# A change to a kernel

A Trainium2 kernel in raw Bass. Each change is traced through the code before it is run; then its result is given, and at the end why.

## The inputs

From the reference program:

~~~python
D_MODEL = 1024
BATCH = 1
SEQ = 256
DEPTH = 2
HEAD_DIM = 64
N_MIXERS = 4
N_HEADS = D_MODEL // (N_MIXERS * HEAD_DIM)
W_A = N_HEADS * HEAD_DIM
W_B = N_HEADS * HEAD_DIM
W_C = N_HEADS * HEAD_DIM
W_D = N_HEADS * HEAD_DIM
D_MIX = W_A + W_B + W_C + W_D
IN_COLS = 3 * W_A + 2 * W_B + 3 * W_C + 3 * W_D
MOBA_BLOCK = 256
MOBA_TOPK = 3
MOBA_Q_CHUNK = 32
SGU_CHUNK = 128
CONV_WIDTH = 3
DILATED_PATTERNS = ((128, 1), (512, 4), (2048, 16))
D_FF = 2816
N_EXPERTS = 8
TOP_K = 2
MOE_BLOCK = 256
N_DENSE = (DEPTH + 1) // 2
N_MOE = DEPTH // 2
RMS_EPS = 1e-6
LN_EPS = 1e-5
ATTN_SCALE = HEAD_DIM ** -0.5
kernel_name = 'hybrid_moba_sgu_conv_dilated_moe_block'
_drawn_inputs = setup_inputs
def setup_inputs(seed: int = 0) -> dict:
    key = jax.random.key(seed)
    ks = jax.random.split(key, 18)
    def nrm(k, shape, scale):
        return jax.random.normal(k, shape, jnp.float32) * scale
    return {
        'x': nrm(ks[0], (BATCH, SEQ, D_MODEL), 1.0),
        'g_mix': 1.0 + nrm(ks[1], (DEPTH, D_MODEL), 0.02),
        'w_in': nrm(ks[2], (DEPTH, D_MODEL, IN_COLS), D_MODEL ** -0.5),
        'sgu_ln_g': 1.0 + nrm(ks[3], (DEPTH, W_B), 0.02),
        'sgu_w': nrm(ks[4], (DEPTH, N_HEADS, SGU_CHUNK, SGU_CHUNK), SGU_CHUNK ** -0.5),
        'sgu_b': nrm(ks[5], (DEPTH, N_HEADS, SGU_CHUNK), 0.02),
        'conv_w': nrm(ks[6], (DEPTH, CONV_WIDTH, W_C), CONV_WIDTH ** -0.5),
        'w_out': nrm(ks[7], (DEPTH, D_MIX, D_MODEL), D_MIX ** -0.5),
        'g_ffn': 1.0 + nrm(ks[8], (DEPTH, D_MODEL), 0.02),
        'dense_w_gate': nrm(ks[9], (N_DENSE, D_MODEL, D_FF), D_MODEL ** -0.5),
        'dense_w_up': nrm(ks[10], (N_DENSE, D_MODEL, D_FF), D_MODEL ** -0.5),
        'dense_w_down': nrm(ks[11], (N_DENSE, D_FF, D_MODEL), D_FF ** -0.5),
        'router_w': nrm(ks[12], (N_MOE, D_MODEL, N_EXPERTS), D_MODEL ** -0.5),
        'moe_w_gate': nrm(ks[13], (N_MOE, N_EXPERTS, D_MODEL, D_FF), D_MODEL ** -0.5),
        'moe_w_up': nrm(ks[14], (N_MOE, N_EXPERTS, D_MODEL, D_FF), D_MODEL ** -0.5),
        'moe_w_down': nrm(ks[15], (N_MOE, N_EXPERTS, D_FF, D_MODEL), D_FF ** -0.5),
        'g_final': 1.0 + nrm(ks[16], (D_MODEL,), 0.02),
    }
def setup_inputs(seed=0):
    import zlib
    import numpy as np
    out = dict(_drawn_inputs(seed))
    spreads = {}
    factors = {'sgu_ln_g': 3.694, 'sgu_b': 3.52, 'g_final': 2.862}
    for name, (base, spread) in spreads.items():
        noise = np.random.default_rng([zlib.crc32(name.encode()), seed]).standard_normal(out[name].shape)
        drawn = base * np.exp(spread * noise) if base else spread * noise
        out[name] = __import__('jax').numpy.asarray(drawn.astype(out[name].dtype))
    for name, factor in factors.items():
        out[name] = (out[name] * factor).astype(out[name].dtype)
    return out
~~~

## The kernel

This version passes the check below. Parts that the changes do not touch are left out, as marked.

~~~python
from contextlib import ExitStack
import concourse.bass as bass
from concourse import mybir
P = 128
TOK = 256
T = TOK // P
D = 1024
KD = D // P
F = 2816
GC = F // 4
HC = GC // 2
UE = 4 * GC
NE = 8
H, DH = 4, 64
W = H * DH
RING = 3
FH = F // 2 // P
C_E, C_IOTA, C_MA, C_MD, C_U, C_ONE, C_CAUS, C_TIE = 0, 258, 386, 642, 898, 1026, 1154, 1282
C_ALL = C_TIE + 64
U_IN, U_OUT, U_DENSE, U_MOE = (0, 39), (11, 50), 15, 54
ORDER = (0, 1, 8, 9, 4, 3, 6, 7, 2, 10, 5)
# ... lines 22 to 29 stand in the diff
PASS_USES = 4 + (NE - 1) * T_USES + T_USES_LAST
T_BANK = (4, 5) * 3 + (4, 5, 0, 1, 2, 3)
def flat_pieces(uu, quarters=11, total=4 * FH):
    q0, out = quarters * uu, []
# ... lines 34 to 39 left out
def build(nc, x, g_mix, w_in, sgu_ln_g, sgu_w, sgu_b, conv_w, w_out, g_ffn, dense_w_gate, dense_w_up, dense_w_down,
          router_w, moe_w_gate, moe_w_up, moe_w_down, g_final, consts, out):
    f32, f32r, i32 = mybir.dt.float32, mybir.dt.float32r, mybir.dt.int32
    ALU, ACT, AX = mybir.AluOpType, mybir.ActivationFunctionType, mybir.AxisListType
    ctx = ExitStack()
    with ctx:
        def sb(name, shape, dt=f32, stack=ctx):
            return stack.enter_context(nc.sbuf_tensor(name, shape, dt))
# ... lines 48 to 52 left out
        xs = sb("xs", [P, T, D])
        hThi = sb("hThi", [P, KD, TOK], f32r)
        hTlo = sb("hTlo", [P, KD, TOK], f32r)
        gain = sb("gain", [P, D])
        cst = sb("cst", [P, C_ALL])
        sgb = sb("sgb", [P, H])
        small = sb("small", [P, 64])
# ... lines 60 to 65 left out
        wr = sb("wr", [P, KD, NE])
        mixer_stack = ExitStack()
        z = sb("z", [P, T, F], stack=mixer_stack)
        ymix = sb("ymix", [P, T, D], stack=mixer_stack)
# ... lines 70 to 88 left out
        sel = sb("sel", [P, T, P], f32r)
        selT = sb("selT", [P, T, P], f32r)
        raw3 = sb("raw3", [P, UE])
        xg_ffn = act_b[:, 0:T * D].rearrange("p (t d) -> p t d", t=T)
        acts = [a[:].rearrange("p (t n) -> p t n", t=T) for a in (act_b, act2)]
        y_hi, y_lo = hThi[:, :, P:TOK], hTlo[:, :, P:TOK]
        aTf = z[:, 0, 0:KD * TOK].rearrange("p (k n) -> p k n", k=KD)
        ps = ctx.enter_context(nc.psum_tensor("ps", [P, 8, 512], f32))
        ident = cst[:, C_E + 2:C_E + 2 + P]
        iota = cst[:, C_IOTA:C_IOTA + P]
        upper = cst[:, C_U:C_U + P]
        ones = cst[:, C_ONE:C_ONE + P]
# ... lines 101 to 103 left out
        unit_used = sem("unit_used")
        x_in, cst_in, gain_in, wr_in = sem("x_in"), sem("cst_in"), sem("gain_in"), sem("wr_in")
        mixc_in, sgw_in = sem("mixc_in"), sem("sgw_in")
        ss_ready, v_ready, sd_ready, rs_ready = sem("ss_ready"), sem("v_ready"), sem("sd_ready"), sem("rs_ready")
        xg_ready, warm = sem("xg_ready"), sem("warm")
        tp_filled, tp_hi, tp_lo = sem("tp_filled"), sem("tp_hi"), sem("tp_lo")
# ... lines 110 to 116 left out
        pT_filled, pT_ready, o_filled, y_ready = sem("pT_filled"), sem("pT_ready"), sem("o_filled"), sem("y_ready")
        x_ready = sem("x_ready")
        d_silu, d_mul, d_tf, d_thi, d_tlo, d_added = (sem("d_silu"), sem("d_mul"), sem("d_tf"), sem("d_thi"),
                                                      sem("d_tlo"), sem("d_added"))
        h_split, hTf_ready, lg_filled, lg_ready = sem("h_split"), sem("hTf_ready"), sem("lg_filled"), sem("lg_ready")
        ex_in, ex_ready, msk_ready, rk_filled, cnt_ready = (sem("ex_in"), sem("ex_ready"), sem("msk_ready"),
                                                            sem("rk_filled"), sem("cnt_ready"))
# ... lines 124 to 132 left out
        f_step = sem("f_step")
        slot_moved = sem("slot_moved")
        def raw_slot(n):
            m = n - U_MOE
# ... lines 137 to 147 stand in the diff
        def _(sp):
# ... lines 149 to 164 stand in the diff
                dst = raw[:, s, 0:rows * width].rearrange("p (k n) -> p k n", k=rows)
                sp.dma_start(dst, v).then_inc(raw_in[s], 16)
            def mixer_constants(l):
                if l:
                    sp.wait_ge(y_ready, l * 7)
                sp.dma_start(convb[:], conv_w[l].partition_broadcast(P)).then_inc(mixc_in, 16)
                sp.dma_start(lngb[:], sgu_ln_g[l].partition_broadcast(P)).then_inc(mixc_in, 16)
                sp.dma_start(sgb[:], sgu_b[l].rearrange("g t -> t g"), allow_slow_non_contiguous=True).then_inc(mixc_in, 16)
            def mixer_sgu(l):
                sp.dma_start(sgw[:], sgu_w[l].rearrange("g t s -> t g s")).then_inc(sgw_in, 16)
# ... lines 175 to 190 left out
            for i, (kind, half, g) in enumerate(DENSE):
                if kind == "d":
                    rows = slice(half * FH * P, (half + 1) * FH * P)
                    column_load(U_DENSE + i, dense_w_down[0][rows], FH, g * 256, 256)
                else:
                    w = {"g": dense_w_gate, "u": dense_w_up}[kind][0]
                    column_load(U_DENSE + i, w, KD, half * 2 * GC + g * HC, HC)
                if i == 4:
                    mixer_constants(1)
                    mixer_sgu(1)
                if i == 8:
                    gain_load(g_mix[1], 2)
# ... lines 203 to 215 stand in the diff
                for i in range(8):
                    src = flat[:, one(e), i // 4, (i % 4) * UE:(i % 4 + 1) * UE].rearrange("p e n -> p (e n)")
                    load(base + 16 + i, src, off=off)
# ... lines 219 to 225 stand in the diff
            with sp.If(most > P):
                with sp.Fori(0, NE) as e2:
                    moe_loads(U_MOE + NE * U_EXPERT, e2 * U_EXPERT, e2)
            for t in range(T):
                sp.wait_ge(f_out, t + 1)
                sp.dma_start(out_t[:, t, :], xs[:, t, :]).then_inc(out_done, 16)
            sp.wait_ge(out_done, 16 * T)
        @block.scalar
        def _(act):
            def split(n, off=0, rounds=0):
                s, (rs, slot, count) = n % RING, raw_slot(n)
                act.wait_ge(raw_in[rs], 16 * count + rounds * 16)
                if n >= RING:
                    act.wait_ge(unit_used, off + (n - RING + 1))
                nc.scalar.activation(whi[:, s, :], slot, ACT.Copy).then_inc(hi_ready, 1)
            def split_w(n, width):
                s = n % RING
                act.wait_ge(raw_in[s], 16 * (n // RING + 1))
                if n >= RING:
                    act.wait_ge(unit_used, n - RING + 1)
# ... lines 246 to 272 stand in the diff
                        act.wait_ge(rs_ready, 2 * l + 1)
                    for t in range(T):
                        nc.scalar.activation(z[:, t, ORDER[m] * W:(ORDER[m] + 1) * W], ps[:, m % 2, t * W:(t + 1) * W],
                                             ACT.Copy, scale=small[:, 6 + t:7 + t]).then_inc(z_ready, 1)
                    if i in (5, 7):
                        a = (i - 5) // 2
                        act.wait_ge(qk_filled, 2 * l + a + 1)
                        nc.scalar.activation(qkT[:, a, :, :].rearrange("p b n -> p (b n)"),
                                             ps[:, 2:4, :].rearrange("p b n -> p (b n)"),
                                             ACT.Copy).then_inc(qk_ready, 1)
# ... lines 283 to 286 left out
                    if i == 9:
                        act.wait_ge(ln_var, l + 1)
                        nc.scalar.activation(small[:, 10:12], small[:, 8:10], ACT.Sqrt).then_inc(ln_sd, 1)
# ... lines 290 to 297 left out
                    if i == 10:
                        act.wait_ge(sgT_filled, l + 1)
                        nc.scalar.activation(sgw[:].rearrange("p g t -> p (g t)"), ps[:, 2, :], ACT.Copy).then_inc(sgT_ready, 1)
                    if i in (11, 12):
                        for j in range(3):
# ... lines 303 to 309 stand in the diff
                    split(U_OUT[l] + 4 + j)
            def dense():
                for i in range(3, 26):
                    n = U_DENSE + i
                    split_w(n, KD * 256 if i >= 24 else UE)
                    kind, half, g = DENSE[i - 3]
                    if kind == "g":
                        act.wait_ge(unit_used, n - 2)
                        if i == 3:
                            act.wait_ge(rs_ready, 2)
                        for t in range(T):
                            nc.scalar.activation(acts[half][:, t, g * HC:(g + 1) * HC], ps[:, t, 0:HC], ACT.Silu,
                                                 scale=small[:, 6 + t:7 + t]).then_inc(d_silu, 1)
                    uses = {12: (0, 1), 13: (2, 3), 14: (4, 5), 22: range(6, 12)}.get(i, ())
                    for u in uses:
                        t, j = divmod(u % 6, 3)
                        m = min(4, FH - 4 * j)
                        act.wait_ge(d_tf, u + 1)
# ... lines 328 to 349 stand in the diff
            act.wait_ge(ex_in, 1)
            nc.scalar.activation(rt[:, 5, :, :], rt[:, 4, :, :], ACT.Exp).then_inc(ex_ready, 1)
            split(U_MOE + 2)
            def gather_copy(use, use_off, part):
                b = use % 2
                act.wait_ge(t_filled[b], use_off + (use // 2 + 1))
                dst = (hThi, hTlo)[part // 2][:, 4 * (part % 2):4 * (part % 2) + 4, 0:P]
                nc.scalar.activation(dst, ps[:, 6 + b, :].rearrange("p (k n) -> p k n", k=4),
                                     ACT.Copy).then_inc(t_freed[b], 1)
            def expert(base, off, rounds, uses, use_off, eo, last):
                use = uses
                for i in range(5, 29):
# ... lines 362 to 375 left out
                    for j in {12: (0,), 13: (1,), 14: (2,), 20: (3, 4), 21: (5,)}.get(i, ()):
                        half, jj = divmod(j, 3)
                        m, b = min(4, FH - 4 * jj), use % 2
                        act.wait_ge(t_filled[b], use_off + (use // 2 + 1))
                        c0 = (half * FH + 4 * jj) * P
# ... lines 381 to 414 left out
        def _(dve):
            steps = [0]
            def link(ins):
                steps[0] += 1
                ins.then_inc(dve_step, 1)
                dve.wait_ge(dve_step, steps[0])
            def split(n, off=0, width=UE):
                s, (_, slot, _) = n % RING, raw_slot(n)
                dve.wait_ge(hi_ready, off + (n + 1))
                nc.vector.tensor_tensor(wlo[:, s, 0:width], slot[:, 0:width], whi[:, s, 0:width].bitcast(f32),
                                        ALU.subtract).then_inc(lo_ready, 1)
            def inverse_root(v, sd, r, t1, step, done=None):
                step(nc.vector.reciprocal(r, sd))
                step(nc.vector.tensor_tensor(t1, r, r, ALU.mult))
                step(nc.vector.scalar_tensor_tensor(t1, t1, -0.5, v, ALU.mult, ALU.mult))
                last = nc.vector.scalar_tensor_tensor(r, t1, 1.5, r, ALU.add, ALU.mult)
                if done is None:
# ... lines 432 to 463 stand in the diff
            def per_head(ap):
                return ap.rearrange("p (h c) -> p h c", h=H)
            def mixer(l, xg):
                bg, cg, xc = (z[:, :, (5 + j) * W:(6 + j) * W] for j in range(3))
                v = z[:, :, 4 * W:5 * W]
                def tap(j):
                    return convb[:, j:j + 1, :].to_broadcast([P, T, W])
                def scores(a):
                    for t, sc in ((0, sc0), (1, sc1)):
                        wd = P * (t + 1)
                        mask = masks[a][:, TOK - wd:TOK].unsqueeze(1).to_broadcast([P, 2, wd])
                        for par in range(2):
                            dve.wait_ge(sc_filled, 8 * l + 4 * a + 2 * t + par + 1)
                            nc.vector.scalar_tensor_tensor(
                                sc[:, a, par::2, :], ps[:, 4 + 2 * t + par, 0:2 * wd].rearrange("p (h n) -> p h n", h=2),
                                float(DH) ** -0.5, mask, ALU.mult, ALU.add).then_inc(sc_read, 1)
                        dve.wait_ge(sc_read, 8 * l + 4 * a + 2 * t + 2)
                        link(nc.vector.tensor_reduce(negmax[:, a, t, :], sc[:, a, :, :], op=ALU.max, axis=AX.X))
                        nc.vector.tensor_scalar(negmax[:, a, t, :], negmax[:, a, t, :], -1.0, None,
                                                ALU.mult).then_inc(nm_ready, 1)
                def attention_out(a):
                    dve.wait_ge(p_ready, 16 * l + 8 * a + 8)
                    link(nc.vector.reciprocal(rinv[:, a, :, :], rowsum[:, a, :, :]))
                    dve.wait_ge(o_filled, 2 * l + a + 1)
                    for t in range(T):
# ... lines 489 to 495 stand in the diff
                        nc.vector.tensor_tensor(sgm[:], sgw[:], cst[:, C_CAUS:C_CAUS + P].unsqueeze(1).to_broadcast([P, H, P]),
                                                ALU.mult).then_inc(sgw_masked, 1)
                    if i == 6:
                        scores(0)
                    if i == 8:
# ... lines 501 to 505 left out
                        nc.vector.tensor_scalar(small[:, 8:10], stats[:, :, 7], 1e-5, None, ALU.add).then_inc(ln_var, 1)
# ... lines 507 to 514 left out
                    if i == 11:
# ... lines 516 to 519 left out
                        nc.vector.tensor_tensor(cg, cg, tap(2), ALU.mult).then_inc(conv_in, 1)
# ... lines 521 to 524 left out
                link(nc.vector.tensor_tensor(yc, ps[:, 7, :].rearrange("p (t c) -> p t c", t=T), cg, ALU.add))
                dve.wait_ge(z_ready, 22 * l + 22)
                nc.vector.tensor_tensor(yc, yc, bg, ALU.mult).then_inc(y_ready, 1)
                dve.wait_ge(sv_filled, l + 1)
                for t in range(T):
                    yb_t = ymix[:, t, W:2 * W]
                    link(nc.vector.tensor_tensor(per_head(yb_t), per_head(ps[:, 2, t * W:(t + 1) * W]), heads(sgb[:]), ALU.add))
                    nc.vector.tensor_tensor(yb_t, yb_t, z[:, t, 3 * W:4 * W], ALU.mult).then_inc(y_ready, 1)
# ... lines 533 to 538 stand in the diff
                    dve.wait_ge(unit_used, U_OUT[l] + j + 1)
                    sl = slice(j * 256, (j + 1) * 256)
# ... lines 541 to 547 stand in the diff
                    if i < 26:
                        split(n, width=KD * 256 if i >= 24 else UE)
                    kind, half, g = DENSE[i - 3]
                    if kind == "u":
                        dve.wait_ge(d_silu, 8 * half + 2 * g + 2)
                        dve.wait_ge(unit_used, n - 2)
                        for t in range(T):
                            a = acts[half][:, t, g * HC:(g + 1) * HC]
                            nc.vector.scalar_tensor_tensor(a, ps[:, 2 + t, 0:HC], small[:, 6 + t:7 + t], a,
                                                           ALU.mult, ALU.mult).then_inc(d_mul, 1)
                    uses = {12: (0, 1), 13: (2, 3), 14: (4, 5), 22: range(6, 12)}.get(i, ())
                    for u in uses:
# ... lines 560 to 562 left out
                        hi, lo = (w[:].rearrange("p (c n) -> p c n", n=TOK)[:, 4 * j:4 * j + m, t * P:(t + 1) * P]
                                  for w in (aThi, aTlo))
                        nc.vector.tensor_tensor(lo, ps[:, T_BANK[u], 0:m * P].rearrange("p (c n) -> p c n", c=m),
                                                hi.bitcast(f32), ALU.subtract).then_inc(d_tlo, 1)
                    if kind == "d":
                        dve.wait_ge(unit_used, n - 2)
                        sl = slice(g * 256, (g + 1) * 256)
                        if half:
                            dve.wait_ge(d_added, 4 * half)
                        nc.vector.tensor_tensor(xs[:, :, sl], ps[:, 6 + g % 2, :].rearrange("p (t n) -> p t n", t=T),
# ... lines 573 to 583 stand in the diff
            dve.wait_ge(cst_in, 16)
            mixer(0, xg_ffn)
            norm(1, 2)
            split(U_DENSE + 2)
            dense()
            norm(2, 3)
            split(U_IN[1] + 2, width=KD * 256)
            mixer(1, xg_ffn)
            norm(3, None)
            dve.wait_ge(h_split, 2)
            dve.wait_ge(rs_ready, 4)
            for t in range(T):
                nc.vector.scalar_tensor_tensor(hlo[:, t, :], xg_ffn[:, t, :], small[:, 6 + t:7 + t],
                                               hhi[:, t, :].bitcast(f32), ALU.mult, ALU.subtract).then_inc(h_split, 1)
# ... lines 598 to 604 stand in the diff
            other = logit.unsqueeze(2).to_broadcast([P, T, NE, NE])
            own = logit.unsqueeze(3).to_broadcast([P, T, NE, NE])
            lower = cst[:, C_TIE:C_TIE + NE * NE].rearrange("p (e f) -> p e f", e=NE)
            link(nc.vector.tensor_tensor(above, other, own, ALU.is_gt))
            link(nc.vector.tensor_tensor(tied, other, own, ALU.is_equal))
            link(nc.vector.tensor_tensor(tied, tied, lower.unsqueeze(1).to_broadcast([P, T, NE, NE]), ALU.mult))
            link(nc.vector.tensor_tensor(above, above, tied, ALU.add))
            link(nc.vector.tensor_reduce(order, above, op=ALU.add, axis=AX.X))
            nc.vector.tensor_scalar(mask, order, 1.5, None, ALU.is_lt).then_inc(msk_ready, 1)
            link(nc.vector.tensor_reduce(vmax[:, :, 0], logit, op=ALU.max, axis=AX.X))
            nc.vector.tensor_tensor(ex0, logit, vmax[:, :, 0:1].to_broadcast([P, T, NE]), ALU.subtract).then_inc(ex_in, 1)
            dve.wait_ge(ex_ready, 1)
            dve.wait_ge(msk_ready, 1)
            link(nc.vector.tensor_tensor(gate, ex1, mask, ALU.mult))
            link(nc.vector.tensor_reduce(den[:, :, 0], gate, op=ALU.add, axis=AX.X))
            link(nc.vector.reciprocal(den[:, :, 1], den[:, :, 0]))
# ... lines 621 to 628 stand in the diff
                    nc.vector.tensor_scalar(sel[:, t, :], iota, slot[:, t, bass.ds(e, 1)], None,
                                            ALU.is_equal).then_inc(sel_ready, 1)
            def a_lo(j, use, use_off, seen):
                half, jj = divmod(j, 3)
                m, b = min(4, FH - 4 * jj), use % 2
                dve.wait_ge(a_hi, seen)
                c0 = (half * FH + 4 * jj) * P
                nc.vector.tensor_tensor(aTlo[:, c0:c0 + m * P], ps[:, 6 + b, 0:m * P],
                                        aThi[:, c0:c0 + m * P].bitcast(f32), ALU.subtract).then_inc(t_freed[b], 1)
            def combine_add(bank, part, e, done):
                t, half = divmod(part, 2)
                xpart = xs[:, t, half * 512:(half + 1) * 512]
                nc.vector.scalar_tensor_tensor(xpart, ps[:, bank, :], gate[:, t, bass.ds(e, 1)], xpart,
                                               ALU.mult, ALU.add).then_inc(done, 1)
# ... lines 643 to 714 left out
        def _(pe):
            def mm(out_ap, lhsT, rhs, start, stop):
                return nc.tensor.matmul(out_ap, lhsT, rhs, start=start, stop=stop)
            def block_unit(n, kh, banks, tiles, off=0):
                s = n % RING
                pe.wait_ge(lo_ready, off + (n + 1))
                for k in range(4):
                    kk = 4 * kh + k
                    first, lastk = kk == 0, kk == KD - 1
                    for t in range(tiles):
                        xh, xl = (h[:, kk, t * P:(t + 1) * P] for h in (hThi, hTlo))
                        for lhsT, w, st, en in ((xh, whi, first, False), (xh, wlo, False, False), (xl, whi, False, lastk)):
                            for h in range(2):
                                c0 = k * GC + h * HC
                                ins = mm(ps[:, banks[t] + h, 0:HC], lhsT, w[:, s, c0:c0 + HC], st, en)
                ins.then_inc(unit_used, 1)
            def flat_unit(n, pieces, hi, lo, banks, tiles, is_first, is_last, off=0):
                s = n % RING
                pe.wait_ge(lo_ready, off + (n + 1))
                for c in sorted({pc[1] for pc in pieces}):
                    row = [pc for pc in pieces if pc[1] == c]
                    for t in range(tiles):
                        for lhsT, w, part in ((hi(c, t), whi, 0), (hi(c, t), wlo, 1), (lo(c, t), whi, 2)):
                            for o, _, half, col, wd in row:
# ... lines 739 to 766 stand in the diff
                        for t in range(T):
                            c0 = 8 * a * W + blk_i * P
                            o0 = (blk_i % 2) * TOK + t * P
                            ins = nc.tensor.transpose(ps[:, 2 + blk_i // 2, o0:o0 + P], z[:, t, c0:c0 + P], ident)
                    ins.then_inc(qk_filled, 1)
                def scores(a):
# ... lines 773 to 775 left out
                    for t in range(T):
                        wd = P * (t + 1)
                        for par in range(2):
                            rows = slice(par * DH, (par + 1) * DH)
                            for hh in range(2):
                                ins = mm(ps[:, 4 + 2 * t + par, hh * wd:(hh + 1) * wd],
                                         qkT[rows, a, hh, t * P:(t + 1) * P], qkT[rows, a, 2 + hh, 0:wd], True, True)
                            ins.then_inc(sc_filled, 1)
                def spatial_columns():
                    pe.wait_ge(sgw_masked, l + 1)
                    for g in range(H):
                        ins = nc.tensor.transpose(ps[:, 2, g * P:(g + 1) * P], sgm[:, g, :], ident)
                    ins.then_inc(sgT_filled, 1)
                def p_columns(a):
# ... lines 790 to 792 left out
                    for j, (t, kb) in enumerate(((0, 0), (1, 0), (1, 1))):
                        pe.wait_ge(p_ready, 16 * l + 8 * a + 4 * (t + 1))
                        sc = (sc0, sc1)[t]
                        for h in range(H):
                            ins = nc.tensor.transpose(ps[:, 3 + j, h * P:(h + 1) * P], sc[:, a, h, kb * P:(kb + 1) * P], ident)
                        ins.then_inc(pT_filled, 1)
                def attend(a):
# ... lines 800 to 802 left out
                    for h in range(H):
# ... lines 804 to 807 left out
                        ins = mm(o1, pT[:, 2, h, :], z[:, 1, vc], False, True)
                    ins.then_inc(o_filled, 1)
                def convolve():
# ... lines 811 to 816 left out
                    mm(ps[:, 7, W:2 * W], cst[:, C_E + 1:C_E + 1 + P], zw1[:, 1, :], False, False)
                    mm(ps[:, 7, W:2 * W], cst[:, C_E + 1 + P:C_E + 1 + 2 * P], zw1[:, 0, :], False, True).then_inc(cv_filled, 1)
                def spatial():
                    pe.wait_ge(sgT_ready, l + 1)
                    pe.wait_ge(vn_ready, l + 1)
                    for t in range(T):
                        for g in range(H):
# ... lines 824 to 834 stand in the diff
                        scores(0)
                    if i == 4:
                        qk_columns(1)
# ... lines 838 to 841 left out
                        p_columns(0)
                    if i == 9:
                        attend(0)
# ... lines 845 to 857 stand in the diff
                    half, v = divmod(u, 6)
                    t, j = divmod(v, 3)
                    if u == 0 or u == 6:
                        pe.wait_ge(d_mul, 8 * half + 8)
                    if 2 <= u < 6:
                        pe.wait_ge(d_tlo, u - 1)
                    for c in range(min(4, FH - 4 * j)):
                        ins = nc.tensor.transpose(ps[:, T_BANK[u], c * P:(c + 1) * P], acts[half][:, t, 4 * j + c::FH], ident)
                    ins.then_inc(d_tf, 1)
                for i, (kind, half, g) in enumerate(DENSE):
                    n, pair = U_DENSE + i, 4 * half + g
# ... lines 869 to 875 stand in the diff
                        column_unit(n, KD, HC, x_hi, x_lo, lambda t: ps[:, 2 + t, 0:HC])
                    if kind == "d":
                        if pair >= 2:
                            pe.wait_ge(d_added, pair - 1)
# ... lines 880 to 914 stand in the diff
                if use >= 2:
                    pe.wait_ge(t_freed[use % 2], use_off + use // 2)
            def read(use, use_off):
                pe.wait_ge(t_freed[use % 2], use_off + (use // 2 + 1))
            def gather(use, use_off, part):
                room(use, use_off)
# ... lines 921 to 927 stand in the diff
                t, half = divmod(part, 2)
                for y, first in ((y_hi, True), (y_lo, False)):
                    ins = mm(ps[:, bank, :], selT[:, t, :], y[:, 4 * half:4 * half + 4, :], first, not first)
                ins.then_inc(done, 1)
            def a_columns(j, use, use_off):
                half, jj = divmod(j, 3)
                room(use, use_off)
                a = act_b[:, half * FH * P:(half + 1) * FH * P]
                for c in range(min(4, FH - 4 * jj)):
                    ins = nc.tensor.transpose(ps[:, 6 + use % 2, c * P:(c + 1) * P], a[:, 4 * jj + c::FH], ident)
                ins.then_inc(t_filled[use % 2], 1)
            def moe_unit(i, base, off, uses, use_off):
# ... lines 940 to 944 left out
                else:
                    half, uu = divmod(i - 16, 4)
# ... lines 947 to 1046 left out
~~~

## The check

Each version is built for the chip and then run in the instruction-level simulator with its race detector on. The run must end, and the outputs must be finite and agree with the reference within bounds. A version can fail by a data race, a semaphore race, a deadlock, NaN or inf, wrong values, a read of memory that it has not written, or a refusal by the build. The simulator fills memory that was never written with NaN and refuses most reads of bytes that still belong to an earlier tile.

## Change 1, to the kernel above

~~~diff
--- before.py
+++ after.py
@@ -22,8 +22,6 @@
 DENSE = ([(w, 0, i) for i in range(4) for w in "gu"] + [("g", 1, 0), ("u", 1, 0), ("g", 1, 1), ("u", 1, 1),
          ("d", 0, 0), ("d", 0, 1), ("g", 1, 2), ("u", 1, 2), ("g", 1, 3), ("u", 1, 3), ("d", 0, 2), ("d", 0, 3)]
          + [("d", 1, i) for i in range(4)])
-XG_STEPS = (2, 4, 4, 4)
-XG_AT = (0, 2, 6, 10, 14)
 U_EXPERT = 24
 FAR = 1000.0
 T_USES, T_USES_LAST = 14, 10
@@ -137,11 +135,15 @@
             s = m % (RING + 1) if m >= 0 else n % RING
             count = n // RING + 1 if m < 0 else m // (RING + 1) + 1 + (U_MOE // RING if s < RING else 0)
             return s, (raw[:, s, :] if s < RING else raw3[:]), count
+        def tp_group(q, b):
+            return (0, 2, 1, 3)[b] if q in (1, 4) else b
+        def tp_bank(q, b):
+            return (2 if q == 3 else 4) + tp_group(q, b)
         block = ctx.enter_context(nc.Block())
         x_t = x[0].rearrange("(t p) d -> p t d", p=P)
         out_t = out[0].rearrange("(t p) d -> p t d", p=P)
         def block_src(w, kh, g):
-            return w.rearrange("(p k) n -> p k n", p=P)[:, 4 * kh:4 * kh + 4, g * GC:(g + 1) * GC]
+            return w.rearrange("(k p) n -> p k n", p=P)[:, 4 * kh:4 * kh + 4, g * GC:(g + 1) * GC]
         def blk(slot_ap):
             return slot_ap.rearrange("p (k n) -> p k n", k=4)
         @block.sync
@@ -149,16 +151,16 @@
             def load(n, src, off, block_unit=False):
                 s, slot, _ = raw_slot(n)
                 if n - U_MOE == RING:
-                    sp.wait_ge(x_ready, 8)
+                    sp.wait_ge(y_ready, 14)
                 else:
                     sp.wait_ge(lo_ready, off + (n - (RING if n - U_MOE < RING else RING + 1) + 1))
                 sp.dma_start(blk(slot) if block_unit else slot, src).then_inc(raw_in[s], 16)
             def gain_load(src, q):
                 if q:
-                    sp.wait_ge(xg_ready, XG_AT[q])
+                    sp.wait_ge(xg_ready, 4 * q)
                 sp.dma_start(gain[:], src.partition_broadcast(P)).then_inc(gain_in, 16)
             def column_load(n, w, rows, c0, width):
-                v = w.rearrange("(p k) n -> p k n", p=P)[:, :, c0:c0 + width]
+                v = w.rearrange("(k p) n -> p k n" if rows == KD else "(p k) n -> p k n", p=P)[:, :, c0:c0 + width]
                 s = n % RING
                 if n >= RING:
                     sp.wait_ge(lo_ready, n - RING + 1)
@@ -203,13 +205,13 @@
             w_in_loads(1, 0, 11)
             gain_load(g_ffn[1], 3)
             w_out_loads(1)
-            sp.dma_start(wr[:], router_w[0].rearrange("(p k) e -> p k e", p=P)).then_inc(wr_in, 16)
+            sp.dma_start(wr[:], router_w[0].rearrange("(k p) e -> p k e", p=P)).then_inc(wr_in, 16)
             def one(e):
                 return slice(e, e + 1) if isinstance(e, int) else bass.ds(e, 1)
             def moe_loads(base, off, e):
                 for i in range(16):
                     w = (moe_w_gate, moe_w_up)[(i % 4) // 2][0]
-                    src = w.rearrange("e (p k) n -> p e k n", p=P)[
+                    src = w.rearrange("e (k p) n -> p e k n", p=P)[
                         :, one(e), 4 * (i % 2):4 * (i % 2) + 4, (i // 4) * GC:(i // 4 + 1) * GC]
                     load(base + i, src.rearrange("p e k n -> p (e k) n"), off=off, block_unit=True)
                 flat = moe_w_down[0].rearrange("e (h p c) n -> p e h (c n)", h=2, p=P)
@@ -219,7 +221,7 @@
             moe_loads(U_MOE, 0, 0)
             with sp.Fori(1, NE) as e:
                 moe_loads(U_MOE + U_EXPERT, (e - 1) * U_EXPERT, e)
-            sp.wait_ge(xg_ready, XG_AT[4])
+            sp.wait_ge(xg_ready, 16)
             sp.dma_start(gain[:], g_final.partition_broadcast(P)).then_inc(gainf_in, 16)
             sp.wait_ge(cnt_ready, 1)
             most = sp.value_load(cnt[0:1, 0:1], min_val=0, max_val=TOK)
@@ -246,27 +248,29 @@
                 nc.scalar.activation(whi[:, s, 0:width], raw[:, s, 0:width], ACT.Copy).then_inc(hi_ready, 1)
             def hi_part(q, b):
                 act.wait_ge(tp_filled, 4 * q + b + 1)
-                t, kq = divmod(b, 2)
-                nc.scalar.activation(hThi[:, 4 * kq:4 * kq + 4, t * P:(t + 1) * P],
-                                     ps[:, 4 + b, :].rearrange("p (k n) -> p k n", k=4), ACT.Copy).then_inc(tp_hi, 1)
-            def norm(q, tq, done, count, hi=None):
+                g = tp_group(q, b)
+                nc.scalar.activation(hThi[:, 2 * g:2 * g + 2, :],
+                                     ps[:, tp_bank(q, b), :].rearrange("p (k n) -> p k n", k=2), ACT.Copy).then_inc(tp_hi, 1)
+            def norm(q, tq, done, count, left, part=hi_part):
                 act.wait_ge(warm, 1)
                 nc.scalar.activation(small[:, 31:32], small[:, 30:31], ACT.Sqrt).then_inc(act_step, 1)
+                if left:
+                    act.wait_ge(unit_used, left)
+                for b in range(3):
+                    part(tq, b)
                 act.wait_ge(done, count)
                 for t in range(T):
                     if t or q:
                         act.wait_ge(ss_ready, 2 * q + t)
                     nc.scalar.activation(yb[:], xs[:, t, :], ACT.Square, accum_out=small[:, t:t + 1]).then_inc(ss_ready, 1)
                     if t == 0:
-                        (hi or hi_part)(tq, 0)
-                        (hi or hi_part)(tq, 1)
-                (hi or hi_part)(tq, 2)
-                (hi or hi_part)(tq, 3)
+                        part(tq, 3)
                 act.wait_ge(v_ready, q + 1)
                 nc.scalar.activation(small[:, 4:6], small[:, 2:4], ACT.Sqrt).then_inc(sd_ready, 1)
             def mixer(l):
                 for i in range(3, 14):
-                    split_w(U_IN[l] + i, KD * 256)
+                    if i < 13:
+                        split_w(U_IN[l] + i, KD * 256)
                     m = i - 3
                     act.wait_ge(unit_used, U_IN[l] + m + 1)
                     if m == 0:
@@ -303,7 +307,9 @@
                             act.wait_ge(pT_filled, 6 * l + 3 * (i - 11) + j + 1)
                             nc.scalar.activation(pT[:, j, :, :].rearrange("p h n -> p (h n)"), ps[:, 3 + j, :],
                                                  ACT.Copy).then_inc(pT_ready, 1)
-                for b in range(4):
+                hi_part(3 * l + 1, 0)
+                split_w(U_OUT[l] + 2, KD * 256)
+                for b in range(1, 4):
                     hi_part(3 * l + 1, b)
                 split_w(U_OUT[l] + 3, KD * 256)
                 for j in range(2):
@@ -328,22 +334,21 @@
                         dst = aThi[:].rearrange("p (c n) -> p c n", n=TOK)[:, 4 * j:4 * j + m, t * P:(t + 1) * P]
                         nc.scalar.activation(dst, ps[:, T_BANK[u], 0:m * P].rearrange("p (c n) -> p c n", c=m),
                                              ACT.Copy).then_inc(d_thi, 1)
-            norm(0, 0, x_in, 16)
+            norm(0, 0, x_in, 16, 0)
             for n in range(3):
                 split_w(n, KD * 256)
             mixer(0)
-            norm(1, 2, x_ready, 4)
+            norm(1, 2, x_ready, 4, U_OUT[0] + 4)
             split(U_DENSE + 2)
             dense()
-            norm(2, 3, d_added, 8)
+            norm(2, 3, d_added, 8, U_DENSE + 20)
             split_w(U_IN[1] + 2, KD * 256)
             mixer(1)
-            def aTf_part(_, b):
-                act.wait_ge(tp_filled, 4 * 5 + b + 1)
-                t, kq = divmod(b, 2)
-                nc.scalar.activation(aTf[:, 4 * kq:4 * kq + 4, t * P:(t + 1) * P],
-                                     ps[:, 4 + b, :].rearrange("p (k n) -> p k n", k=4), ACT.Copy).then_inc(hTf_ready, 1)
-            norm(3, 5, x_ready, 8, hi=aTf_part)
+            def aTf_part(q, b):
+                act.wait_ge(tp_filled, 4 * q + b + 1)
+                nc.scalar.activation(aTf[:, 2 * b:2 * b + 2, :],
+                                     ps[:, tp_bank(q, b), :].rearrange("p (k n) -> p k n", k=2), ACT.Copy).then_inc(hTf_ready, 1)
+            norm(3, 5, x_ready, 8, 0, part=aTf_part)
             act.wait_ge(rs_ready, 4)
             for t in range(T):
                 nc.scalar.activation(hhi[:, t, :], xg_ffn[:, t, :], ACT.Copy, scale=small[:, 6 + t:7 + t]).then_inc(h_split, 1)
@@ -432,32 +437,26 @@
                     step(last)
                 else:
                     last.then_inc(done, 1)
-            def gained(q, xg, step, sl):
-                if step == 0:
+            def gained(q, xg, b):
+                if b == 0:
                     dve.wait_ge(gain_in, 16 * (q + 1))
-                if isinstance(sl, int):
-                    nc.vector.tensor_tensor(xg[:, sl, :], xs[:, sl, :], gain[:], ALU.mult).then_inc(xg_ready, 1)
-                else:
-                    nc.vector.tensor_tensor(xg[:, :, sl], xs[:, :, sl], gain[:, sl].unsqueeze(1).to_broadcast([P, T, 256]),
-                                            ALU.mult).then_inc(xg_ready, 1)
+                sl = slice(b * 256, (b + 1) * 256)
+                nc.vector.tensor_tensor(xg[:, :, sl], xs[:, :, sl], gain[:, sl].unsqueeze(1).to_broadcast([P, T, 256]),
+                                        ALU.mult).then_inc(xg_ready, 1)
             def norm(q, tq):
-                dve.wait_ge(ss_ready, 2 * q + 1)
                 if tq is not None:
-                    lo_part(tq, 0)
-                    lo_part(tq, 1)
+                    for b in range(4):
+                        lo_part(tq, b)
                 dve.wait_ge(ss_ready, 2 * q + 2)
                 nc.vector.tensor_scalar(small[:, 2:4], small[:, 0:2], 1.0 / D, 1e-6, ALU.mult, ALU.add).then_inc(v_ready, 1)
-                if tq is not None:
-                    lo_part(tq, 2)
-                    lo_part(tq, 3)
                 dve.wait_ge(sd_ready, q + 1)
                 inverse_root(small[:, 2:4], small[:, 4:6], small[:, 6:8], small[:, 12:14], link, rs_ready)
             def lo_part(q, b):
                 dve.wait_ge(tp_hi, 4 * q + b + 1)
-                t, kq = divmod(b, 2)
-                nc.vector.tensor_tensor(hTlo[:, 4 * kq:4 * kq + 4, t * P:(t + 1) * P],
-                                        ps[:, 4 + b, :].rearrange("p (k n) -> p k n", k=4),
-                                        hThi[:, 4 * kq:4 * kq + 4, t * P:(t + 1) * P].bitcast(f32),
+                g = tp_group(q, b)
+                nc.vector.tensor_tensor(hTlo[:, 2 * g:2 * g + 2, :],
+                                        ps[:, tp_bank(q, b), :].rearrange("p (k n) -> p k n", k=2),
+                                        hThi[:, 2 * g:2 * g + 2, :].bitcast(f32),
                                         ALU.subtract).then_inc(tp_lo, 1)
             def heads(ap):
                 return ap.unsqueeze(2).to_broadcast([P, H, DH])
@@ -489,7 +488,7 @@
                         c0 = 3 * a * W
                         nc.vector.tensor_tensor(per_head(ymix[:, t, c0:c0 + W]), per_head(ps[:, (6, 1)[a], t * W:(t + 1) * W]),
                                                 heads(rinv[:, a, t, :]), ALU.mult).then_inc(y_ready, 1)
-                for i in range(3, 14):
+                for i in range(3, 13):
                     split(U_IN[l] + i, width=KD * 256)
                     if i == 3:
                         dve.wait_ge(sgw_in, 16 * (l + 1))
@@ -533,6 +532,7 @@
                 attention_out(1)
                 for b in range(4):
                     lo_part(3 * l + 1, b)
+                split(U_OUT[l] + 2, width=KD * 256)
                 for j in range(4):
                     if j < 3:
                         split(U_OUT[l] + 3 + j, width=UE if j else KD * 256)
@@ -541,7 +541,7 @@
                     nc.vector.tensor_tensor(xs[:, :, sl], ps[:, j, :].rearrange("p (t n) -> p t n", t=T), xs[:, :, sl],
                                             ALU.add).then_inc(x_ready, 1)
                     dve.wait_ge(x_ready, 4 * l + j + 1)
-                    gained(2 * l + 1, xg, j, sl)
+                    gained(2 * l + 1, xg, j)
             def dense():
                 for i in range(3, 27):
                     n = U_DENSE + i
@@ -573,11 +573,11 @@
                                                 xs[:, :, sl], ALU.add).then_inc(d_added, 1)
                         if half:
                             dve.wait_ge(d_added, 4 + g + 1)
-                            gained(2, ymix, g, sl)
+                            gained(2, ymix, g)
             nc.vector.memset(small[:, 30:31], 1.0).then_inc(warm, 1)
             dve.wait_ge(x_in, 16)
-            for t in range(T):
-                gained(0, ymix, t, t)
+            for b in range(4):
+                gained(0, ymix, b)
             norm(0, 0)
             for n in range(3):
                 split(n, width=KD * 256)
@@ -598,7 +598,7 @@
             logit, order, mask, far, ex0, ex1, gate, slot, vmax, den = (rt[:, j, :, :] for j in range(10))
             dve.wait_ge(lg_filled, 1)
             for t in range(T):
-                link(nc.vector.tensor_scalar(logit[:, t, :], ps[:, 0, t * NE:(t + 1) * NE], small[:, 6 + t:7 + t], None,
+                link(nc.vector.tensor_scalar(logit[:, t, :], ps[:, t, 0:NE], small[:, 6 + t:7 + t], None,
                                              ALU.mult))
             above = yb[:, 0:T * NE * NE].rearrange("p (t e f) -> p t e f", t=T, e=NE)
             tied = yb[:, T * NE * NE:2 * T * NE * NE].rearrange("p (t e f) -> p t e f", t=T, e=NE)
@@ -621,8 +621,8 @@
             link(nc.vector.tensor_tensor(gate, gate, den[:, :, 1:2].to_broadcast([P, T, NE]), ALU.mult))
             link(nc.vector.tensor_scalar(far, mask, -FAR, FAR, ALU.mult, ALU.add))
             dve.wait_ge(rk_filled, 1)
-            link(nc.vector.tensor_tensor(slot, ps[:, 1, 0:T * NE].rearrange("p (t e) -> p t e", t=T), far, ALU.add))
-            link(nc.vector.tensor_reduce(vmax[:, 0, 1:2], ps[:, 1, T * NE:(T + 1) * NE], op=ALU.max, axis=AX.X))
+            link(nc.vector.tensor_tensor(slot, ps[:, 2, 0:T * NE].rearrange("p (t e) -> p t e", t=T), far, ALU.add))
+            link(nc.vector.tensor_reduce(vmax[:, 0, 1:2], ps[:, 2, T * NE:(T + 1) * NE], op=ALU.max, axis=AX.X))
             nc.vector.tensor_copy(cnt[:], vmax[:, 0, 1:2]).then_inc(cnt_ready, 1)
             def select(e):
                 for t in range(T):
@@ -739,28 +739,46 @@
                                 ins = mm(ps[:, banks[t] + half, col:col + wd], lhsT, w[:, s, o:o + wd],
                                          is_first(c) and part == 0, is_last(c) and part == 2)
                 ins.then_inc(unit_used, 1)
-            def column_unit(n, rows, width, hi, lo, out_ap, before=lambda t: None):
+            def column_unit(n, rows, width, hi, lo, out_ap, before=lambda t, j: None, order=None):
                 s = n % RING
                 pe.wait_ge(lo_ready, n + 1)
                 for t in range(T):
-                    before(t)
-                    for k in range(rows):
+                    for j, k in enumerate(order or range(rows)):
+                        before(t, j)
                         w0, w1 = whi[:, s, k * width:(k + 1) * width], wlo[:, s, k * width:(k + 1) * width]
-                        mm(out_ap(t), hi(k, t), w0, k == 0, False)
+                        mm(out_ap(t), hi(k, t), w0, j == 0, False)
                         mm(out_ap(t), hi(k, t), w1, False, False)
-                        ins = mm(out_ap(t), lo(k, t), w0, False, k == rows - 1)
+                        ins = mm(out_ap(t), lo(k, t), w0, False, j == rows - 1)
                 ins.then_inc(unit_used, 1)
+            def parts_of(q):
+                def wait(t, j):
+                    if t == 0 and j % 2 == 0:
+                        pe.wait_ge(tp_lo, 4 * q + j // 2 + 1)
+                return wait
             def x_hi(k, t):
                 return hThi[:, k, t * P:(t + 1) * P]
             def x_lo(k, t):
                 return hTlo[:, k, t * P:(t + 1) * P]
-            def transposes(rows):
-                for b in range(4):
-                    t, kq = divmod(b, 2)
-                    for k in range(4):
-                        ins = nc.tensor.transpose(ps[:, 4 + b, k * P:(k + 1) * P], rows[:, t, 4 * kq + k::KD], ident)
-                    ins.then_inc(tp_filled, 1)
+            def transposes(q, b, rows):
+                for k in range(2):
+                    for t in range(T):
+                        c0 = (2 * tp_group(q, b) + k) * P
+                        ins = nc.tensor.transpose(ps[:, tp_bank(q, b), (k * T + t) * P:(k * T + t + 1) * P],
+                                                  rows[:, t, c0:c0 + P], ident)
+                ins.then_inc(tp_filled, 1)
+            def x_transposes(q, norm_q, b, rows):
+                pe.wait_ge(xg_ready, 4 * norm_q + b + 1)
+                transposes(q, b, rows)
+            def route(b):
+                pe.wait_ge(hTf_ready, b + 1)
+                for t in range(T):
+                    for k in (2 * b, 2 * b + 1):
+                        ins = mm(ps[:, t, 0:NE], aTf[:, k, t * P:(t + 1) * P], wr[:, k, :], k == 0, k == KD - 1)
+                return ins
             def mixer(l):
+                def y_transposes(b):
+                    pe.wait_ge(y_ready, 7 * l + (2, 3, 5, 7)[b])
+                    transposes(3 * l + 1, b, ymix)
                 def qk_columns(a):
                     pe.wait_ge(z_ready, 22 * l + 4 * a + 4)
                     for blk_i in range(4):
@@ -824,11 +842,11 @@
                             ins = mm(ps[:, 2, t * W + g * DH:t * W + (g + 1) * DH], sgw[:, g, :],
                                      z[:, t, 4 * W + g * DH:4 * W + (g + 1) * DH], True, True)
                     ins.then_inc(sv_filled, 1)
-                pe.wait_ge(tp_lo, 4 * (3 * l) + 4)
                 for i in range(11):
                     if i >= 2:
                         pe.wait_ge(z_ready, 22 * l + 2 * (i - 1))
-                    column_unit(U_IN[l] + i, KD, 256, x_hi, x_lo, lambda t: ps[:, i % 2, t * W:(t + 1) * W])
+                    column_unit(U_IN[l] + i, KD, 256, x_hi, x_lo, lambda t: ps[:, i % 2, t * W:(t + 1) * W],
+                                **({} if i else dict(before=parts_of(3 * l))))
                     if i == 2:
                         qk_columns(0)
                     if i == 3:
@@ -845,13 +863,26 @@
                         p_columns(1)
                         convolve()
                     if i == 10:
+                        pe.wait_ge(pT_ready, 6 * l + 6)
+                        y_transposes(0)
                         spatial()
                         attend(1)
-                pe.wait_ge(y_ready, 7 * l + 7)
-                transposes(ymix)
-                pe.wait_ge(tp_lo, 4 * (3 * l + 1) + 4)
+                for b in range(1, 4):
+                    y_transposes(b)
                 for i in range(4):
-                    column_unit(U_OUT[l] + i, KD, 256, x_hi, x_lo, lambda t: ps[:, i, t * W:(t + 1) * W])
+                    column_unit(U_OUT[l] + i, KD, 256, x_hi, x_lo, lambda t: ps[:, i, t * W:(t + 1) * W],
+                                **({} if i else dict(before=parts_of(3 * l + 1), order=(0, 1, 4, 5, 2, 3, 6, 7))))
+                    if i:
+                        x_transposes(3 * l + 2, 2 * l + 1, i - 1, xg_ffn)
+                    if l and i == 2:
+                        pe.wait_ge(wr_in, 16)
+                        pe.wait_ge(x_ready, 4 * l + 2)
+                    if l and i >= 2:
+                        route(i - 2)
+                x_transposes(3 * l + 2, 2 * l + 1, 3, xg_ffn)
+                if l:
+                    route(2)
+                    route(3).then_inc(lg_filled, 1)
             def dense():
                 hi_v, lo_v = (w[:].rearrange("p (c n) -> p c n", n=TOK) for w in (aThi, aTlo))
                 def columns(u):
@@ -869,7 +900,8 @@
                     if kind == "g":
                         if pair:
                             pe.wait_ge(d_silu, 2 * pair)
-                        column_unit(n, KD, HC, x_hi, x_lo, lambda t: ps[:, t, 0:HC])
+                        column_unit(n, KD, HC, x_hi, x_lo, lambda t: ps[:, t, 0:HC],
+                                    **({} if i else dict(before=parts_of(2))))
                     if kind == "u":
                         if pair:
                             pe.wait_ge(d_mul, 2 * pair)
@@ -880,35 +912,25 @@
                         column_unit(n, FH, 256, lambda c, t: hi_v[:, c, t * P:(t + 1) * P],
                                     lambda c, t: lo_v[:, c, t * P:(t + 1) * P],
                                     lambda t: ps[:, 6 + g % 2, t * 256:(t + 1) * 256],
-                                    lambda t: pe.wait_ge(d_tlo, 6 * half + 3 * t + 3))
+                                    lambda t, j: None if j else pe.wait_ge(d_tlo, 6 * half + 3 * t + 3))
+                        if half and g:
+                            x_transposes(3, 2, g - 1, ymix)
                     for u in {9: (0, 1), 10: (2, 3), 11: (4, 5), 19: range(6, 12)}.get(i, ()):
                         columns(u)
             pe.wait_ge(cst_in, 16)
-            pe.wait_ge(xg_ready, XG_AT[1])
-            transposes(ymix)
+            for b in range(4):
+                x_transposes(0, 0, b, ymix)
             mixer(0)
-            pe.wait_ge(xg_ready, XG_AT[2])
-            transposes(xg_ffn)
-            pe.wait_ge(tp_lo, 4 * 2 + 4)
             dense()
-            pe.wait_ge(xg_ready, XG_AT[3])
-            transposes(ymix)
+            x_transposes(3, 2, 3, ymix)
             mixer(1)
-            pe.wait_ge(xg_ready, XG_AT[4])
-            transposes(xg_ffn)
-            pe.wait_ge(hTf_ready, 4)
-            pe.wait_ge(wr_in, 16)
-            for t in range(T):
-                for k in range(KD):
-                    ins = mm(ps[:, 0, t * NE:(t + 1) * NE], aTf[:, k, t * P:(t + 1) * P], wr[:, k, :], k == 0, k == KD - 1)
-            ins.then_inc(lg_filled, 1)
             pe.wait_ge(msk_ready, 1)
             m0, m1 = rt[:, 2, 0, :], rt[:, 2, 1, :]
-            mm(ps[:, 1, 0:NE], upper, m0, True, True)
-            mm(ps[:, 1, NE:2 * NE], ones, m0, True, False)
-            mm(ps[:, 1, NE:2 * NE], upper, m1, False, True)
-            mm(ps[:, 1, 2 * NE:3 * NE], ones, m0, True, False)
-            mm(ps[:, 1, 2 * NE:3 * NE], ones, m1, False, True).then_inc(rk_filled, 1)
+            mm(ps[:, 2, 0:NE], upper, m0, True, True)
+            mm(ps[:, 2, NE:2 * NE], ones, m0, True, False)
+            mm(ps[:, 2, NE:2 * NE], upper, m1, False, True)
+            mm(ps[:, 2, 2 * NE:3 * NE], ones, m0, True, False)
+            mm(ps[:, 2, 2 * NE:3 * NE], ones, m1, False, True).then_inc(rk_filled, 1)
             pe.wait_ge(h_split, 4)
             pe.wait_ge(cnt_ready, 1)
             def room(use, use_off):
@@ -921,7 +943,7 @@
                 h = (hhi, hlo)[part // 2]
                 for k in range(4):
                     for t in range(T):
-                        ins = mm(ps[:, 6 + use % 2, k * P:(k + 1) * P], h[:, t, 4 * (part % 2) + k::KD], sel[:, t, :],
+                        ins = mm(ps[:, 6 + use % 2, k * P:(k + 1) * P], h[:, t, (4 * (part % 2) + k) * P:(4 * (part % 2) + k + 1) * P], sel[:, t, :],
                                  t == 0, t == 1)
                 ins.then_inc(t_filled[use % 2], 1)
             def combine(bank, part, done):
~~~

### Trace

1. Hunks in order.
   - `XG_STEPS`/`XG_AT` are deleted; `tp_group` and `tp_bank` are added.
   - Weight views become `(k p)` for KD-row loads, `wr` and the MoE gate/up weights.
   - The `raw3` load waits `y_ready` 14 instead of `x_ready` 8. Gain loads wait `4 * q`.
   - ACT: `hi_part` handles two k groups for both t; `norm` takes `left`; the split of U_OUT+2 moves after the loop; `aTf_part` changes alike.
   - DVE: `gained` goes by column slice; `lo_part` and the U_OUT+2 split move; logits are read from banks 0 and 1, ranks from bank 2.
   - PE: `column_unit` gains per-k waits and an order; transposes are cut into parts; `route` enters mixer(1); x transposes enter the out projection and dense; gather takes contiguous columns.

2. Do layouts agree? `transposes` takes `rows[:, t, c0:c0 + P]` with c0 = (2g+k)*128, so partition p of chunk kk holds feature kk*128+p. The weights use `(k p) n -> p k n`: the same feature. The PSUM column is (k*T+t)*P, which viewed as k=2 gives n = t*128 + token, fitting `hThi[:, 2 * g:2 * g + 2, :]`. Dense down keeps `(p k)` with `c::FH`, because FH=11 is not KD. Gather uses `(4*(part%2)+k)*P`, matching MoE `(k p)`; `wr` matches `aTf`. The helpers `w_in_loads` and `w_out_loads` are partly unprinted. Values agree on every printed line.

3. Counts of `xg_ready`: each norm now gives four increments, 4, 8, 12, 16. `gain_load` waits 4*q, the final load 16, `x_transposes` 4*norm_q+b+1. `tp_filled`, for q=0..5, reaches 24; `aTf_part` with q=5 waits 21..24. `tp_lo` reaches 20 for q=0..4. All consistent.

4. y order. For q 1 and 4, groups run 0,2,1,3: columns A, conv, SGU, D. Waits are 7l+(2,3,5,7). Printed DVE increments: one for conv (`yc`, `bg`), two for SGU, two for `attention_out(1)`. `attention_out(0)`'s call is unprinted, but its two must come first for this count. The unit order `(0, 1, 4, 5, 2, 3, 6, 7)` at j=0,2,4,6 waits parts 0..3, so j=2 reads k=4, which part 1 (group 2) wrote. The start and stop flags moved to j. Correct.

5. Banks of y parts: b=0 takes bank 4, b=1 bank 6, b=2 bank 5, b=3 bank 7. Bank 4 held pT: `pe.wait_ge(pT_ready, 6 * l + 6)` covers all six ACT copies. Bank 6 held attend(0)'s result, read before `y_ready` 7l+3; bank 7 held the conv, read by the link before that same increment; bank 5 is pT again. Out unit 0 writes bank 0, read by ACT at m=10, and DVE waited `z_ready` 22l+22 before conv's increment. Bank 1 (attend(1)) is closed by `y_ready` 7l+7, bank 2 by 7l+5.

6. Does moving split 13 deadlock? At l=0, PE runs unit 10, then wants pT_ready 6 and y_ready 2. ACT at i=12 needs unit_used 10 and 9-type units already issued; i=13 copies m=10 after unit_used 11. It then waits tp_filled 5 in `hi_part(1,0)`, which PE gives before spatial. `split_w(13)` needs unit_used 11: met. DVE needs sv_filled, which PE issues next, then o_filled, then four `lo_part`, then split 13. PE unit 11 needs lo_ready 12 and the tp_lo parts: available. ACT `split_w(14)` needs unit 11, after its hi parts. No cycle. hThi is overwritten only after PE's later transpose, so units 0..10 are finished.

7. Out loop with x transposes, l=0. After unit 12, PE waits xg_ready 5; DVE j=0 needs split 14, and ACT needs unit 11: fine. After unit 13 it waits xg 6; j=1 needs split 15, ACT unit 12. After unit 14 it waits xg 7; j=2 needs split 16, ACT unit 13. Banks 4..7 were released by tp_lo in unit 11. ACT's `hi_part(2,·)` overwrites hThi that units 11..14 read: `left` = 15 means unit 14 has finished.

8. Dense tail. At d(1,1), part 0 of q=3 goes to bank 2, up to bank 5 for b=3. Those banks held column transposes u=6..11, and the d(1,·) unit waits d_tlo 12 before. Output banks are 6 and 7, so disjoint. `left` = 35; the last gate/up unit is index 17 (n=32), so hThi is free. PE after unit 36 waits xg 9: DVE at i=23 needs split 38, which needs unit 35. After unit 38 it waits xg 11: DVE's split 40 needs unit 37. It progresses. Mixer(1)'s qk_columns in banks 2 and 3 follow unit 39's tp_lo waits.

9. Could `route` stall or hit a live bank? At i=2, PE waits `x_ready` 6, so DVE has read banks 0 and 1. hTf_ready 1 needs ACT past split(55), which waits unit_used 53: unit 52, already issued. `aTf_part(5,0)` needs tp_filled 21, from i=1. Out unit 53 uses bank 3, not 0 or 1. Each t has its own bank, so k==0's start does not clear the other's bits; the Trainium skill's PSUM page makes the clear cover one bank. `wr_in`: SP reaches that DMA after load 53, which waits lo_ready 51 only. Route(3) needs part 3, issued after x_ready 8 and one Square. aTf lies in z, whose readers all precede y_ready 14. Rank matmuls into bank 2 wait msk_ready, after DVE's j=2 read.

10. The norm body: three parts, then Square of t=0, then part 3. DVE takes four `lo_part` before ss_ready; ACT never waits on DVE's lo before its own four parts are done, so no cycle. Part 3's transpose does not depend on the Square. Later gather uses banks 6 and 7 after route(3), hence after all `aTf_part` reads.

11. `raw3` at y_ready 14: which bytes does it cover? After that value, y transposes still read ymix, while z, scores and pT are finished. The allocations between ymix and sel are left out, so overlap with ymix cannot be shown. raw3 must already avoid aTf, since the earlier guard did not order those two. The wait cannot deadlock, being met earlier than x_ready 8.

12. No printed line yields a fault. The riskiest access is the earlier raw3 DMA, with its addresses unprinted; among visible ones it is `route` writing banks 0 and 1 amid the out projection, closed by `pe.wait_ge(x_ready, 4 * l + 2)`. The forecast is a pass, with doubt left for raw3's placement and the unprinted waits.

Verdict before the run: it passes the check (chance of passing: 75 in 100).

### Result

The version passed the check.

## Why change 1 passed

A near version failed with a data race:

~~~text
PsumBankConflict: PSUM bank conflict (core 0): PE WRITE(ps) and the earlier Activation READ(ps) both use PSUM bank 4, partitions 0-31, and nothing orders them: the earlier instruction is Activation instruction #67 and engine PE is only synchronized with Activation instructions through #63.
Prior Instruction I-693 : ACT Activation wait:S[pT_filled]>=5 out=[dt.float32@pT_set+512:[[1536, 128], [1, 512]]] in=[dt.float32@ps_set+2048:[[4096, 128], [1, 512]], 0, 1, 0] func=ActivationFunctionType.Copy  update:S[pT_ready]++1
[cut]
~~~

From that version to this one:

~~~diff
--- before.py
+++ after.py
@@ -864,4 +864,5 @@
                         convolve()
                     if i == 10:
+                        pe.wait_ge(pT_ready, 6 * l + 6)
                         y_transposes(0)
                         spatial()
~~~

For l=0, `y_transposes(0)` is now issued on PE before `spatial()` and `attend(1)`. Its target is `tp_bank(1, 0)`, PSUM bank 4. That bank also takes the j=1 transpose of `p_columns(1)` through `ps[:, 3 + j, ...]`, which ACT copies to `pT` after `pT_filled` 6*0 + 3*1 + 1 + 1 = 5.

The wait inside `y_transposes(0)`, `y_ready` 7l+2, is met by the two `attention_out(0)` results (their count is inferred, the call is not printed), and it says nothing about the second set of pT copies. The added `pe.wait_ge(pT_ready, 6 * l + 6)` does: ACT increments `pT_ready` once per copy, three per set.

The near version lacks only that line. Its message names a PE write and the ACT read waiting `pT_filled` >= 5 at offset 2048, which is 4*512, bank 4, with PE synchronized only through ACT #63 while the read is #67.

The rule is in the message and on the PSUM page of the Trainium skill: two engines on one bank and quadrant must be ordered. In the kernel before the change, PE waited `y_ready` 7l+7 before any y transpose, after `attend(1)` had been read.

On a chip. No chip run of this version is shown, and a pass in the simulator leaves that open.

The trace in hindsight. Step 5 decided it, naming the pT reads in bank 4 and `pT_ready` 6l+6. Step 8 is false in "Those banks held column transposes u=6..11": by `T_BANK`, u=8 and u=9 are in banks 0 and 1, and banks 2 to 5 held u=10, 11, 6 and 7. The `d_tlo` wait of 12 still covers them. Step 11 rested on left-out allocations; the pass settles its `raw3` doubt for the simulator run only. Steps 2 and 4 leaned on unprinted helpers and an unprinted `attention_out(0)` call.

To carry over. When a PSUM write is moved ahead of work that used to follow other waits, find the last access to that bank, read or write, on each other engine and check that a wait still printed before the write covers that exact access.
